# A change to a kernel

A Trainium2 kernel in raw Bass. Each change is traced through the code before it is run; then its result is given, and at the end why.

## The inputs

From the reference program:

~~~python
D_MODEL = 1024
BATCH = 1
SEQ = 256
DEPTH = 2
N_MIXERS = 2
MIX_WIDTH = 2 * D_MODEL
EPS = 1e-6
MEM_LEN = 256
MEM_HEADS = 4
MEM_WIDTH = MIX_WIDTH // 4
MEM_HEAD_DIM = MEM_WIDTH // MEM_HEADS
SSD_HEAD_DIM = 64
SSD_INNER = MIX_WIDTH - MEM_WIDTH
SSD_HEADS = SSD_INNER // SSD_HEAD_DIM
SSD_GROUPS = 4
SSD_HEADS_PER_GROUP = SSD_HEADS // SSD_GROUPS
SSD_STATE = 128
SSD_CONV = 4
SSD_CHUNK = 128
SSD_CONV_DIM = SSD_INNER + 2 * SSD_GROUPS * SSD_STATE
SSD_IN = SSD_INNER + SSD_CONV_DIM + SSD_HEADS + MEM_WIDTH
SB_HEAD_DIM = 128
SB_WIDTH = MIX_WIDTH - MEM_WIDTH
SB_HEADS = SB_WIDTH // SB_HEAD_DIM
SB_BLOCK = 128
SB_IN = 3 * SB_WIDTH + MEM_WIDTH
FFN_HIDDEN = ((-(-8 * D_MODEL // 3) + 255) // 256) * 256
N_SSD_LAYERS = (DEPTH + 1) // 2
N_SB_LAYERS = DEPTH // 2
kernel_name = "hybrid_ssd_stickbreak_memxattn_trunk"
~~~

The reference program's inputs, by name, type and shape:

~~~text
x: float32 [1, 256, 1024]
mem: float32 [1, 256, 1024]
mix_norm_g: float32 [2, 1024]
ffn_norm_g: float32 [2, 1024]
mem_norm_g: float32 [1024]
mem_w_kv: float32 [2, 1024, 1024]
mem_q_norm_g: float32 [2, 128]
mem_k_norm_g: float32 [2, 128]
ssd_w_in: float32 [1, 1024, 4632]
ssd_conv_w: float32 [1, 4, 2560]
ssd_conv_b: float32 [1, 2560]
ssd_dt_bias: float32 [1, 24]
ssd_a_log: float32 [1, 24]
ssd_d: float32 [1, 24]
ssd_norm_g: float32 [1, 1536]
ssd_w_out: float32 [1, 2048, 1024]
sb_w_in: float32 [1, 1024, 5120]
sb_q_norm_g: float32 [1, 128]
sb_k_norm_g: float32 [1, 128]
sb_w_out: float32 [1, 2048, 1024]
ffn_w_gate_up: float32 [2, 1024, 5632]
ffn_w_down: float32 [2, 2816, 1024]
~~~

## The kernel

This version passes the check below. Parts that the changes do not touch are left out, as marked.

~~~python
from contextlib import ExitStack
import concourse.bass as bass
from concourse import mybir
P = 128
SEQ, D, MEM = 256, 1024, 256
TOK = SEQ // P
KT = D // P
MIX = 2 * D
MEM_W = MIX // 4
MEM_HEADS = 4
INNER = MIX - MEM_W
GROUPS, STATE, HP = 4, 128, 64
HEADS = INNER // HP
HPG = HEADS // GROUPS
GW = INNER // GROUPS
CONV = 4
CONV_DIM = INNER + 2 * GROUPS * STATE
SB_HEADS = INNER // P
FFN = ((-(-8 * D // 3) + 255) // 256) * 256
EPS = 1e-6
FT = CONV_DIM // P
MT = MIX // P
HT = FFN // P
SCALE = float(P) ** -0.5
RING = 4
COLS = 512
UNIT_KT = 4
QM0 = INNER + CONV_DIM
DTQ = (HEADS + MEM_W) // 2
XB = INNER
IN0 = [("dtq0", QM0, DTQ), ("dtq1", QM0 + DTQ, DTQ),
       ("B", XB + INNER, COLS), ("C", XB + INNER + COLS, COLS),
       ("xs0", XB, COLS), ("xs1", XB + COLS, COLS), ("xs2", XB + 2 * COLS, COLS),
       ("km0", 0, COLS), ("vm0", MEM_W, COLS), ("km1", 0, COLS), ("vm1", MEM_W, COLS),
       ("z0", 0, COLS), ("z1", COLS, COLS), ("z2", 2 * COLS, COLS)]
IN1 = [("qm1", 3 * INNER, COLS)] + [(f"k{j}", INNER + j * COLS, COLS) for j in range(3)] + \
      [b for j in range(3) for b in ((f"q{j}", j * COLS, COLS), (f"v{j}", 2 * INNER + j * COLS, COLS))]
FFN_BLOCKS = FFN // 256
OUT0_ROWS = [12, 14, 0, 2, 4, 6, 8, 10]
OUT1_ROWS = [0, 2, 4, 6, 8, 10, 12, 14]
DOWN_ROWS = list(range(0, HT, 2))
U_IN0 = 0
U_OUT0 = U_IN0 + 2 * len(IN0)
U_FFN0 = U_OUT0 + len(OUT0_ROWS)
U_DOWN0 = U_FFN0 + 2 * FFN_BLOCKS
U_IN1 = U_DOWN0 + len(DOWN_ROWS)
U_OUT1 = U_IN1 + 2 * len(IN1)
U_FFN1 = U_OUT1 + len(OUT1_ROWS)
U_DOWN1 = U_FFN1 + 2 * FFN_BLOCKS
UNITS = U_DOWN1 + len(DOWN_ROWS)
U_SEG = 17
# ... lines 52 to 59 left out
PLAN = {u: [] for u in range(-1, UNITS)}
def _plan():
    def at(u, *steps):
        PLAN[u] += steps
    def block_end(name):
        names = [n for n, _, _ in IN0]
        if name in names:
            return U_IN0 + 2 * names.index(name) + 1
        return U_IN1 + 2 * [n for n, _, _ in IN1].index(name) + 1
    def input_transposes(u, p):
        at(u, *[("xT", p, t, h) for t in range(TOK) for h in range(2)])
# ... lines 71 to 95 left out
    at(17, ("xsn", 2, 0), ("xsn", 2, 1))
    at(17, ("hT", "km0", 0), ("hT", "km0", 1))
    gc = [(g, c) for g in range(GROUPS) for c in range(TOK)]
    for i in range(len(gc) + 2):
        if 1 <= i <= len(gc):
            at(U_SEG + i, ("seg", *gc[i - 1]))
        if i >= 2:
            g, c = gc[i - 2]
            at(U_SEG + i, ("yd", g, c))
            at(U_SEG + i, ("yo", g) if c else ("st", g))
    at(21, ("hT", "km1", 0), ("hT", "km1", 1))
    def memory_attention(l, u_scores, u_p0, u_o0, u_p1, u_o1):
        for u, (hp, t) in zip(u_scores, [(0, 0), (0, 1), (1, 0), (1, 1)]):
            at(u, ("sc", l, hp, t))
        at(u_p0, ("pT", l, 0), ("pT", l, 1))
        at(u_o0, ("mo", l, 0))
        at(u_p1, ("pT", l, 2), ("pT", l, 3))
        at(u_o1, ("mo", l, 1))
    at(26, ("gate", 0))
    memory_attention(0, (22, 23, 24, 25), 26, 27, 27, 27)
    at(27, ("gate", 1))
    at(28, *[("yT", j) for j in range(3)])
    at(29, *[("yT", j) for j in range(3, 6)])
    input_transposes(U_FFN0 - 1, 1)
    for l, u in ((0, U_FFN0), (1, U_FFN1)):
        for j in range(FFN_BLOCKS):
            at(u + 2 * j + 2, ("ffnT", l, j))
    input_transposes(U_IN1 - 1, 2)
    for n in ("qm1", "k0", "k1", "k2", "q0", "q1", "q2"):
        at(block_end(n) + 2, ("hT", n, 0), ("hT", n, 1))
    u = block_end("v0") + 1
    late = []
    for p in range(SB_HEADS // 2):
        a, b = 2 * p, 2 * p + 1
        at(u, ("z", a), ("z", b))
        at(u + 1, ("C", a), ("C", b))
        late += [(u + 2, ("O", a), ("O", b))]
        u += 2
    for step in late:
        at(*step)
    e = block_end("q2")
    memory_attention(1, (e, e, e + 2, e + 2), e + 4, e + 6, e + 7, e + 8)
    input_transposes(U_FFN1 - 1, 3)
_plan()
NO_BANK = ("gate", "silu", "seg")
USES = {s: i for i, s in enumerate(s for u in sorted(PLAN) for s in PLAN[u] if s[0] not in NO_BANK)}
NAT = {"qm0": ("hT", "qm0", 1), "B": ("xb", 0, 1), "C": ("xb", 1, 1), "xs0": ("xb", 2, 1),
       "xs1": ("xb", 3, 1), "xs2": ("xb", 4, 1), "km0": ("hT", "km0", 1), "km1": ("hT", "km1", 1)}
NAT.update({n: ("hT", n, 1) for n in ("qm1", "k0", "k1", "k2", "q0", "q1", "q2")})
NAT_ORDER = list(NAT)
HEAD_NORMS = [n for n in NAT_ORDER if n[0] in "kq"]
CONV_TILES = [12, 16, 0, 4, 8]
def trunk(nc, x, mem, mix_norm_g, ffn_norm_g, mem_norm_g, mem_w_kv, mem_q_norm_g, mem_k_norm_g,
          ssd_w_in, ssd_conv_w, ssd_conv_b, ssd_dt_bias, ssd_a_log, ssd_d, ssd_norm_g, ssd_w_out,
          sb_w_in, sb_q_norm_g, sb_k_norm_g, sb_w_out, ffn_w_gate_up, ffn_w_down, out):
    F, R, I32 = mybir.dt.float32, mybir.dt.float32r, mybir.dt.int32
    ACT, ALU, AX = mybir.ActivationFunctionType, mybir.AluOpType, mybir.AxisListType
    ctx = ExitStack()
    with ctx:
        def sb(name, shape, dt=F):
            return ctx.enter_context(nc.sbuf_tensor(name, shape, dt))
        def under(specs):
            guards = [nc.sbuf_tensor(*s) for s in specs]
            made = [g.__enter__() for g in guards]
            for g in reversed(guards):
                g.__exit__(None, None, None)
            return made
        UW = UNIT_KT * COLS
# ... lines 164 to 168 left out
        xr = sb("xr", [P, TOK, D])
# ... lines 170 to 176 left out
        ones = sb("ones", [P, P])
        ROWS_A, ROWS_B = 80 + 20 + 8, 16 + 12 + 6
        vrow = sb("vrow", [P, 3, P])
# ... lines 180 to 184 left out
        def cols(n):
            taken[0] += n
            return small[:, taken[0] - n:taken[0]]
        bias_b, alog_b, d_b = cols(HEADS), cols(HEADS), cols(HEADS)
# ... lines 189 to 203 left out
        bcT, xsT, bn, gm, xpad, xdte, seg = under(
            [("bcT", [P, 8, SEQ], F), ("xsT", [P, 4, SEQ], F), ("bn", [P, 4, P], F),
             ("gm", [P, GROUPS, 2, P], F), ("xpad", [P, 2, HPG, P], F), ("xdte", [P, GW], F),
             ("seg", [P, 2, HPG, P], F)])
# ... lines 208 to 210 left out
        zs = sb("zs", [P, TOK, INNER])
# ... lines 212 to 218 left out
        memn = zs[:, :, 0:D]
# ... lines 220 to 224 left out
        def qmT(l, h):
            return qmT0[:, h:h + 2, :] if l == 0 else hg[h // 2][:].rearrange("p (a b) t -> p a (b t)", a=2)
        acc = [[ctx.enter_context(nc.psum_tensor(f"acc{i}{j}", [P, COLS], F)) for j in range(2)]
               for i in range(2)]
        bank = [ctx.enter_context(nc.psum_tensor(f"bank{i}", [P, COLS], F)) for i in range(4)]
        cs_rows = nc.dram_tensor("cs_rows", (TOK * GROUPS, HPG * P), F, kind="Internal").ap()
        sems = {}
        def S(name):
            if name not in sems:
                sems[name] = ctx.enter_context(nc.semaphore(name))
            return sems[name]
        raw_landed = [S(f"raw_landed{i}") for i in range(RING)]
        hi_ready, lo_ready, unit_used = S("hi_ready"), S("lo_ready"), S("unit_used")
        acc_done = S("acc_done")
        acc_free = [S(f"acc_free{i}") for i in range(2)]
        bank_full = [S(f"bank_full{i}") for i in range(4)]
        bank_read = [S(f"bank_read{i}") for i in range(4)]
        def col_unit(w, c0, width, half):
            rows = w[half * UNIT_KT * P:(half + 1) * UNIT_KT * P, c0:c0 + width]
            return rows.rearrange("(t p) n -> p t n", p=P)
        def gate_up_unit(l, j, half):
            return [col_unit(ffn_w_gate_up[l], g * FFN + j * 256, 256, half) for g in range(2)]
        def row_unit(w, kt):
            return w[kt * P:(kt + 2) * P, :].rearrange("(t p) n -> p t n", p=P)
        SRC = []
# ... lines 250 to 259 left out
        LANDED = []
        for u, (src, _) in enumerate(SRC):
            LANDED.append((LANDED[u - RING] if u >= RING else 0) + 16 * (2 if isinstance(src, list) else 1))
        ENDS = {}
        for i, (name, _, width) in enumerate(IN0):
            ENDS[U_IN0 + 2 * i + 1] = ("block", A_IN0 + i, name, width)
        for i, (name, _, width) in enumerate(IN1):
# ... lines 267 to 277 left out
        def wait_acc(eng, u, j, rows_j=None):
            kind, a = ENDS[u][:2]
            if j == (3 if kind == "rows" else 1):
                eng.wait_ge(unit_used, u + 1)
            else:
                eng.wait_ge(acc_done, done_before[a] + j + 1)
        ROWS_AT = [A_OUT0, A_DOWN0, A_OUT1, A_DOWN1]
        MODE = {}
# ... lines 286 to 294 left out
        def wait_acc_read(eng, a, j):
            eng.wait_ge(acc_free[a % 2], col_free[a] - TOK + j + 1)
        def T(step):
            return bank[USES[step] % 4]
        def wait_full(eng, step):
            eng.wait_ge(bank_full[USES[step] % 4], USES[step] // 4 + 1)
        def wait_read(eng, step):
            eng.wait_ge(bank_read[USES[step] % 4], USES[step] // 4 + 1)
        def filled(step, ins):
            ins.then_inc(bank_full[USES[step] % 4], 1)
        def read(step, ins):
            ins.then_inc(bank_read[USES[step] % 4], 1)
        BLOCK_ACC = {n: A_IN0 + i for i, (n, _, _) in enumerate(IN0)}
        BLOCK_ACC.update({n: A_IN1 + i for i, (n, _, _) in enumerate(IN1)})
        def natb(name):
            return nat[NAT_ORDER.index(name) % 2]
        def each(ap, n):
            return ap.unsqueeze(2).broadcast_to([P, ap.shape[1], n])
        def whole(ap, k):
            return ap.unsqueeze(1).broadcast_to([P, k, ap.shape[1]])
        def heads_of(c, g, n=HPG, first=0):
            at = c * HEADS + g * HPG + first
            return slice(at, at + n)
        def conv_w(j, ft):
            return vcol[:, j * FT + ft:j * FT + ft + 1]
        def conv_b(ft):
            return vcol[:, 80 + ft:81 + ft]
        MIX_G = ROWS_A + ROWS_B
        XT_GAIN = [MIX_G, ROWS_A, MIX_G + KT, ROWS_A + KT, 100]
        NORM_G = ROWS_A + 16
        MQ, MK, SQ_, SK_ = ROWS_A + 28, ROWS_A + 30, ROWS_A + 32, ROWS_A + 33
        def xt_index(step):
            if step[0] == "memT":
                return 4 + 2 * step[1] + step[2]
            _, p, t, h = step
            return (0 if p == 0 else 4 + 4 * p) + 2 * t + h
        SC_ORDER = [(l, hp, t) for l in range(2) for hp in range(2) for t in range(TOK)]
        block = ctx.enter_context(nc.Block())
        @block.sync
        def _(sp):
            def small_loads():
                rows = [(0, 0, ssd_conv_w[0].rearrange("j (f p) -> (j f) p", p=P)),
                        (0, 80, ssd_conv_b[0].rearrange("(f p) -> f p", p=P)),
                        (0, 100, mem_norm_g.rearrange("(f p) -> f p", p=P)),
                        (1, 0, ffn_norm_g.rearrange("l (f p) -> (l f) p", p=P)),
                        (1, 16, ssd_norm_g[0].rearrange("(f p) -> f p", p=P)),
                        (1, 28, mem_q_norm_g), (1, 30, mem_k_norm_g), (1, 32, sb_q_norm_g), (1, 33, sb_k_norm_g)]
                for b, r, v in rows:
                    sp.dma_start(vrow[r:r + v.shape[0], b, :], v).then_inc(S("vectors_landed"), 16)
                for dst, v in ((bias_b, ssd_dt_bias), (alog_b, ssd_a_log), (d_b, ssd_d)):
                    sp.dma_start(dst, v.broadcast_to([P, HEADS])).then_inc(S("head_vectors_landed"), 16)
                for t in range(TOK):
                    sp.dma_start(memn[:, t, :], mem[0, t * P:(t + 1) * P, :]).then_inc(S("mem_landed"), 16)
            def cs_out():
                wait_read(sp, ("csT",))
                sp.dma_start(cs_rows.rearrange("k (h t) -> (k h) t", h=HPG),
                             vrow[0:TOK * HEADS, 2, :]).then_inc(S("cs_rows_written"), 16)
            def decays_in(i):
                g, c = i // TOK, i % TOK
                sp.wait_ge(S("cs_rows_written"), 16)
                if i >= 2:
                    wait_full(sp, ("yd", g - 1, c))
                k = c * GROUPS + g
                sp.dma_start(seg[:, i % 2].rearrange("p h t -> p (h t)"),
                             cs_rows[k:k + 1, :].broadcast_to([P, HPG * P])).then_inc(S(f"decays_landed{i % 2}"), 16)
            for u in range(UNITS):
                if u == 2:
                    sp.wait_ge(S("x_landed0"), 16)
                if u == RING:
                    small_loads()
                src, n = SRC[u]
                if u >= RING:
                    sp.wait_ge(unit_used, u - RING + 1)
                srcs = src if isinstance(src, list) else [src]
                dst = raw[u % RING][:, 0:n].rearrange("p (t g n) -> p t g n", t=srcs[0].shape[1], g=len(srcs))
                for g, part in enumerate(srcs):
                    sp.dma_start(dst[:, :, g, :], part).then_inc(raw_landed[u % RING], 16)
                if u == 4 + RING:
                    cs_out()
                if U_SEG <= u - RING < U_SEG + TOK * GROUPS:
                    decays_in(u - RING - U_SEG)
        @block.gpsimd
        def _(pool):
            made = [0]
            def link(ins):
                made[0] += 1
                ins.then_inc(S("pool_seq"), 1)
                pool.wait_ge(S("pool_seq"), made[0])
            link(nc.gpsimd.memset(ones[:], 1.0))
            for m, op, cm, step in ((ident, ALU.is_equal, 1, -1), (tle, ALU.is_ge, -1, 1),
                                    (tlt, ALU.is_gt, -1, 1), (tgt, ALU.is_gt, 1, -1)):
                nc.gpsimd.affine_select(out=m[:], in_=ones[:], compare_op=op, fill=0.0, base=0,
                                        pattern=[[step, P]], channel_multiplier=cm).then_inc(S("masks"), 1)
            nc.gpsimd.memset(xpad[:].rearrange("p c h n -> p (c h n)"), 0.0).then_inc(S("xpad_clear"), 1)
            pool.wait_ge(S("xpad_clear"), 1)
            def scan_inputs(g, c):
                if g == 0 and c == 0:
                    for j in range(3):
                        for t in range(TOK):
                            wait_read(pool, ("xsn", j, t))
                    pool.wait_ge(S("dtdte"), 1)
                if g:
                    wait_full(pool, ("yd", g - 1, c))
                xg = y[:, c, g * GW:(g + 1) * GW].rearrange("p (j e n) -> p j e n", e=2, n=HP)
                xp = xpad[:, c].rearrange("p (j e) n -> p j e n", e=2)
                dg = dt[:, heads_of(c, g)].rearrange("p (j e) -> p j e", e=2)
                for e in range(2):
                    last = nc.gpsimd.tensor_tensor(xp[:, :, e, e * HP:(e + 1) * HP], xg[:, :, e, :],
                                                   each(dg[:, :, e], HP), ALU.mult)
                last.then_inc(S("xpad"), 1)
                if c == 0:
                    if g:
                        wait_full(pool, ("st", g - 1))
                    nc.gpsimd.tensor_tensor(xdte[:].rearrange("p (h n) -> p h n", n=HP),
                                            y[:, 0, g * GW:(g + 1) * GW].rearrange("p (h n) -> p h n", n=HP),
                                            each(dte[:, heads_of(0, g)], HP), ALU.mult).then_inc(S("xdte"), 1)
                pool.wait_ge(S("xpad"), 2 * g + c + 1)
                pool.wait_ge(S("xdte"), g + 1)
                yg = y[:, c, g * GW:(g + 1) * GW].rearrange("p (h n) -> p h n", n=HP)
                nc.gpsimd.tensor_tensor(yg, yg, each(d_b[:, heads_of(0, g)], HP), ALU.mult).then_inc(S("skip"), 1)
            def diag_mask(buf, s):
                v = buf[:, s].rearrange("p (b t) -> p b t", t=P)[:, 0:3:2, :]
                return nc.gpsimd.tensor_tensor(v, v, whole(tlt[:], 2), ALU.mult)
            for u in range(-1, UNITS):
                for step in PLAN[u]:
                    kind = step[0]
                    if kind == "seg":
                        scan_inputs(step[1], step[2])
                    elif kind == "yo":
                        g = step[1]
                        wait_read(pool, ("yd", g, 1))
                        wait_read(pool, step)
                        yg = y[:, 1, g * GW:(g + 1) * GW]
                        nc.gpsimd.tensor_tensor(yg, yg, yoff[:], ALU.add).then_inc(S("y_whole"), 1)
                    elif kind == "z":
                        wait_read(pool, step)
                        diag_mask(spb, step[1] % 2).then_inc(S("sp_masked"), 1)
                    elif kind == "C":
                        pool.wait_ge(S("w_exp"), step[1] + 1)
                        diag_mask(lsb, step[1] % 4).then_inc(S("w_masked"), 1)
        @block.scalar
        def _(act):
            made = [0]
            def link(ins):
                made[0] += 1
                ins.then_inc(S("act_seq"), 1)
                act.wait_ge(S("act_seq"), made[0])
            def f(out_, in_, func=ACT.Copy, **k):
                return nc.scalar.activation(out_, in_, func, **k)
            act.dma_start(vrow[0:16, 2, :], mix_norm_g.rearrange("l (f p) -> (l f) p", p=P)).then_inc(S("gain_landed"), 16)
            for t in range(TOK):
                act.dma_start(xr[:, t, :], x[0, t * P:(t + 1) * P, :]).then_inc(S(f"x_landed{t}"), 16)
            act.preload_act_table_set("natural_log_exp_and_others")
            split_at = [0]
            def split_to(u):
                while split_at[0] < min(u, UNITS):
                    v = split_at[0]
                    n = SRC[v][1]
                    act.wait_ge(raw_landed[v % RING], LANDED[v])
                    f(hi[v % RING][:, 0:n], raw[v % RING][:, 0:n]).then_inc(hi_ready, 1)
                    split_at[0] += 1
            ssq_sums = [0]
            def sum_squares(p, src):
                i = ssq_sums[0]
                for t in range(TOK):
                    f(sq[:], src[:, t, :], ACT.Square, accum_out=ssq_x[:, t:t + 1]).then_inc(S("x_ssq"), 1)
                    act.wait_ge(S("x_ssq"), TOK * i + t + 1)
                ssq_sums[0] += 1
# ... lines 463 to 499 left out
            def dt_scan():
                act.wait_ge(S("dt_biased"), 1)
                link(f(dta, dtv, ACT.Abs))
                link(f(dta, dta, ACT.Exp, scale=-1.0))
                f(dta, dta, ACT.Ln, bias=1.0).then_inc(S("dt_log"), 1)
                act.wait_ge(S("head_vectors_landed"), 48)
                f(alog_b, alog_b, ACT.Exp).then_inc(S("dt_log"), 1)
            def step_xT(step):
                i = xt_index(step)
                mem_ = step[0] == "memT"
                t, h = step[-2:]
                dst = (mT_hi if mem_ else aT_hi)[:, 4 * h:4 * h + 4, t * P:(t + 1) * P]
                act.wait_ge(S("hg"), i + 1)
                f(dst, hg[i % 2][:]).then_inc(S("aT_hi"), 1)
            def conv_first(i, h):
                step, n = ("xb", i, h), 2 * i + h
                ft = CONV_TILES[i] + 2 * h
                wait_full(act, step)
                if n >= 2:
                    act.wait_ge(S("conv_silu"), n - 1)
                for q in range(2):
                    last = f(conv[n % 2][:, q, :], T(step)[:, q * SEQ:(q + 1) * SEQ], ACT.Identity,
                             scale=conv_w(3, ft + q), bias=conv_b(ft + q))
                last.then_inc(S("conv_first"), 1)
            def conv_silu(i, h):
                wait_read(act, ("xb", i, h))
                if i >= 3 and h == 0:
                    wait_full(act, ("xsn", i - 3, 1))
                dst = bcT[:, 4 * i + 2 * h:4 * i + 2 * h + 2, :] if i < 2 else xsT[:, 2 * h:2 * h + 2, :]
                f(dst, conv[h][:], ACT.Silu).then_inc(S("conv_silu"), 1)
            def steps(step):
                kind = step[0]
                if kind in ("xT", "memT"):
                    step_xT(step)
                elif kind == "cs":
                    wait_read(act, step)
                    f(dte, dte, ACT.Exp).then_inc(S("cs_exp"), 1)
                    f(ecs, cs[:, HEADS:2 * HEADS], ACT.Exp).then_inc(S("cs_exp"), 1)
                elif kind == "hT":
                    _, name, h = step
# ... lines 540 to 562 left out
                elif kind == "seg":
                    i = 2 * step[1] + step[2]
                    act.wait_ge(S("seg_diff"), i + 1)
                    s = seg[:, i % 2].rearrange("p h l -> p (h l)")
                    f(s, s, ACT.Exp).then_inc(S("seg_exp"), 1)
                elif kind == "st":
                    g = step[1]
                    wait_full(act, step)
                    if g:
                        wait_full(act, ("yo", g - 1))
                    read(step, f(state[:], T(step)[:, 0:GW]))
                elif kind == "gate":
                    half = step[1]
                    s = slice(0, 2 * COLS) if half == 0 else slice(2 * COLS, INNER)
                    for t in range(TOK):
                        f(zs[:, t, s], zs[:, t, s], ACT.Silu).then_inc(S("z_silu"), 1)
                    for g in (2 * half, 2 * half + 1):
                        act.wait_ge(S("gated"), g + 1)
                        for t in range(TOK):
                            at = 4 * half + 2 * t + g % 2
                            f(sq[:, 0:GW], y[:, t, g * GW:(g + 1) * GW], ACT.Square,
                              accum_out=ssqy[:, at:at + 1]).then_inc(S("y_ssq"), 1)
                            act.wait_ge(S("y_ssq"), TOK * g + t + 1)
                elif kind == "yT":
                    j = step[1]
                    wait_full(act, step)
# ... lines 589 to 603 left out
                elif kind == "pT":
                    _, l, h = step
                    wait_full(act, step)
                    if h >= 2:
                        wait_full(act, ("mo", l, 0))
                    read(step, f(pmT[l][:, h % 2].rearrange("p m t -> p (m t)"), T(step)[:]))
                elif kind == "mo":
# ... lines 611 to 640 left out
            for u in range(-1, UNITS):
                if ("xT", 0, 0, 0) in PLAN[u] or u in ENDS and ENDS[u][0] == "rows":
                    if u == UNITS - 1:
                        break
                    for t in range(TOK):
                        split_to(u + 2 + t)
                        for step in PLAN[u]:
                            if step[0] == "xT" and step[2] == t:
                                steps(step)
                    split_to(u + 4)
                    if u == -1:
                        for t in range(TOK):
                            act.wait_ge(S(f"x_landed{t}"), 16)
                        sum_squares(0, xr)
                    else:
                        i = ENDS[u][2]
                        act.wait_ge(S("x_added"), 4 * (i + 1))
                        sum_squares(i + 1, xr)
                    if u in (U_FFN0 - 1, U_FFN1 - 1):
                        act.preload_act_table_set("silu_and_others")
                    continue
                split_to(u + 3)
                if u in ENDS:
                    kind, a = ENDS[u][:2]
                    if kind == "block":
                        end_block(u, a, *ENDS[u][2:])
                        if ENDS[u][2] == "dtq0":
                            dt_scan()
                    elif kind == "ffn":
                        l, j = ENDS[u][2:]
                        if j == 0:
                            act.wait_ge(S("rstd"), 3 + 2 * l)
                        for t in range(TOK):
                            wait_acc(act, u, t)
                            f(sg[:, j % 2, t, :], acc[a % 2][t][:, 0:256], ACT.Silu,
                              scale=rstd_x[2 * l + 1][:, t:t + 1]).then_inc(S("gate_silu"), 1)
                for step in PLAN[u]:
                    steps(step)
                if u == 3:
                    act.wait_ge(S("mem_landed"), 32)
                    sum_squares(4, memn)
            for t in range(TOK):
                for h in range(2):
                    act.wait_ge(S("x_added"), 13 + 2 * t + h)
                    c = slice(h * COLS, (h + 1) * COLS)
                    act.dma_start(out[0, t * P:(t + 1) * P, c], xr[:, t, c]).then_inc(S("out_written"), 16)
            act.wait_ge(S("out_written"), 64)
        @block.vector
        def _(dve):
            made = [0]
            def link(ins):
                made[0] += 1
                ins.then_inc(S("dve_seq"), 1)
                dve.wait_ge(S("dve_seq"), made[0])
            v = nc.vector
            split_at = [0]
            def split_to(u):
                while split_at[0] < min(u, UNITS):
                    w = split_at[0]
                    n = SRC[w][1]
                    dve.wait_ge(hi_ready, w + 1)
                    v.tensor_tensor(lo[w % RING][:, 0:n], raw[w % RING][:, 0:n],
                                    hi[w % RING][:, 0:n].bitcast(F), ALU.subtract).then_inc(lo_ready, 1)
                    split_at[0] += 1
            def rsqrt(dst, ssq, n, count, done, nth):
                a, h, t = v8[:, 0:n], h8[:, 0:n], t8[:, 0:n]
                link(v.tensor_scalar(a, ssq, 1.0 / count, EPS, ALU.mult, ALU.add))
# ... lines 708 to 718 left out
            def row_norm(p, i):
                dve.wait_ge(S("x_ssq"), TOK * i)
                rsqrt(rstd_x[p], ssq_x, 2, D, S("rstd"), i)
            def input_tile(first):
# ... lines 723 to 729 left out
                for h, step in enumerate(halves):
                    sl = (slice(None), slice(4 * h, 4 * h + 4), slice(t * P, (t + 1) * P))
                    dve.wait_ge(S("aT_hi"), xt_index(step) + 1)
                    read(step, v.tensor_tensor((mT_lo if mem_ else aT_lo)[sl], hg[h][:],
                                               (mT_hi if mem_ else aT_hi)[sl].bitcast(F), ALU.subtract))
            def steps(step):
                kind = step[0]
                if kind == "par" and step[1] == 0:
# ... lines 738 to 748 left out
                elif kind == "cs":
# ... lines 750 to 752 left out
                    dve.wait_ge(S("cs_exp"), 2)
                    v.tensor_tensor(dte, dte, dt[:, 0:HEADS], ALU.mult).then_inc(S("dtdte"), 1)
                elif kind == "xb":
                    _, i, h = step
# ... lines 757 to 804 left out
                elif kind == "gate":
                    half = step[1]
                    dve.wait_ge(S("z_silu"), TOK * (half + 1))
                    dve.wait_ge(S("y_whole"), 2 * half + 2)
                    for g in (2 * half, 2 * half + 1):
                        s = slice(g * GW, (g + 1) * GW)
                        v.tensor_tensor(y[:, :, s], y[:, :, s], zs[:, :, s], ALU.mult).then_inc(S("gated"), 1)
                    dve.wait_ge(S("y_ssq"), TOK * 2 * (half + 1))
                    ryh = ry[:, 4 * half:4 * half + 4]
                    rsqrt(ryh, ssqy[:, 4 * half:4 * half + 4], 4, GW, S("y_rstd"), half + 1)
# ... lines 815 to 838 left out
                elif kind == "mo":
                    _, l, hp = step
                    dve.wait_ge(S("mo_hi"), 2 * l + hp + 1)
                    s = slice(12 + 2 * hp, 14 + 2 * hp)
                    read(step, v.tensor_tensor(oT_lo[l][:, s, :].rearrange("p h t -> p (h t)"), T(step)[:],
# ... lines 844 to 871 left out
            def head_norm(name):
                i = HEAD_NORMS.index(name)
                dve.wait_ge(S("squares"), i + 1)
                link(v.reduce_sum(ssq8, sq[:].rearrange("p (h n) -> p h n", n=P), axis=AX.X))
                rsqrt(r8, ssq8, 8, P, S("head_rstd"), i + 1)
                b = natb(name)[:].rearrange("p t (h n) -> p (t h) n", n=P)
                v.tensor_tensor(b, b, each(r8, P), ALU.mult).then_inc(S("nat_normed"), 1)
            for u in range(-1, UNITS):
                rows = u in ENDS and ENDS[u][0] == "rows"
                if u == -1 or rows:
# ... lines 882 to 885 left out
                    for t in range(TOK):
                        for h in range(2 if rows else 0):
                            wait_acc(dve, u, 2 * t + h)
                            xs_ = xr[:, t, h * COLS:(h + 1) * COLS]
                            v.tensor_tensor(xs_, acc[(ENDS[u][1] + t) % 2][h][:], xs_,
                                            ALU.add).then_inc(S("x_added"), 1)
                        split_to(u + 2 + t)
                        if u < UNITS - 1:
                            input_tile(("xT", i, t, 0))
                    if u < UNITS - 1:
                        split_to(u + 4)
                        row_norm(i, i + 2 if i else 1)
                    continue
                split_to(u + 3)
                if u in ENDS:
                    kind, a = ENDS[u][:2]
                    name = ENDS[u][2]
                    if kind == "block" and name == "dtq0":
                        dve.wait_ge(S("head_vectors_landed"), 48)
                        for t in range(TOK):
                            wait_acc_read(dve, a, t)
                        b2 = dtv.rearrange("p (t h) -> p t h", t=TOK)
                        v.tensor_tensor(b2, b2, whole(bias_b, TOK), ALU.add).then_inc(S("dt_biased"), 1)
                        dve.wait_ge(S("dt_log"), 2)
                        link(v.scalar_tensor_tensor(dt, dtv, 0.0, dta, ALU.max, ALU.add))
                        v.scalar_tensor_tensor(da.rearrange("p (t h) -> p t h", t=TOK),
                                               dt.rearrange("p (t h) -> p t h", t=TOK), -1.0,
                                               whole(alog_b, TOK), ALU.mult, ALU.mult).then_inc(S("da"), 1)
                    elif kind == "block" and (name in HEAD_NORMS or name == "dtq1"):
                        head_norm("qm0" if name == "dtq1" else name)
                    elif kind == "ffn":
                        l, j = ENDS[u][2:]
                        n = FFN_BLOCKS * l + j
                        if j >= 2:
                            wait_full(dve, ("ffnT", l, j - 2))
                        for t in range(TOK):
                            dve.wait_ge(S("gate_silu"), TOK * n + t + 1)
                            v.scalar_tensor_tensor(un[:, j % 2, t, :], acc[a % 2][t][:, 256:512],
                                                   rstd_x[2 * l + 1][:, t:t + 1], sg[:, j % 2, t, :],
                                                   ALU.mult, ALU.mult).then_inc(acc_free[a % 2], 1)
                for step in PLAN[u]:
                    steps(step)
                if u == 3:
                    row_norm(4, 2)
        @block.tensor
        def _(pe):
            mm = nc.tensor.matmul
            def begin(step):
                i = USES[step]
                if i >= 4:
                    pe.wait_ge(bank_read[i % 4], i // 4)
                return bank[i % 4]
            def tr(dst, src):
                return nc.tensor.transpose(dst, src, ident[:])
            def products(ps, stat_hi, stat_lo, mov_hi, mov_lo, first, last):
                mm(ps, stat_hi, mov_lo, start=first, stop=False)
                mm(ps, stat_hi, mov_hi, start=False, stop=False)
                return mm(ps, stat_lo, mov_hi, start=False, stop=last)
            def wait_acc_free(a, j):
                b = a - 2
                if b < 0:
                    return
                if b in MODE:
                    _, i, t = MODE[b]
                    pe.wait_ge(S("x_added"), 4 * i + 2 * t + j + 1)
                else:
                    wait_acc_read(pe, b, j)
            def col_products(u, a, half, t, width, act_hi, act_lo):
                s = u % RING
                pe.wait_ge(lo_ready, u + 1)
                if half == 0:
                    wait_acc_free(a, t)
                for k in range(UNIT_KT):
                    kt = half * UNIT_KT + k
                    tt, w = slice(t * P, (t + 1) * P), slice(k * width, (k + 1) * width)
                    last = products(acc[a % 2][t][:, 0:width], act_hi[:, kt, tt], act_lo[:, kt, tt],
                                    hi[s][:, w], lo[s][:, w], kt == 0, kt == KT - 1)
                return last
# ... lines 964 to 976 left out
            def steps(step):
# ... lines 978 to 981 left out
                if kind == "par" and step[1] == 0:
                    pe.wait_ge(S("gain_landed"), 16)
                    pe.wait_ge(S("masks"), 4)
                    last = nc.tensor.transpose(b[:, 0:16], vrow[0:16, 2, :], ident[0:16, 0:16])
                elif kind == "par":
                    pe.wait_ge(S("vectors_landed"), 144)
                    pe.wait_ge(S("masks"), 4)
                    nc.tensor.transpose(b[:, 0:ROWS_A], vrow[0:ROWS_A, 0, :], ident[0:ROWS_A, 0:ROWS_A])
                    last = nc.tensor.transpose(b[:, P:P + ROWS_B], vrow[0:ROWS_B, 1, :], ident[0:ROWS_B, 0:ROWS_B])
                elif kind == "xT":
                    _, p, t, h = step
                    if p == 0:
                        pe.wait_ge(S(f"x_landed{t}"), 16)
                    else:
                        pe.wait_ge(S("x_added"), 4 * (p - 1) + 2 * t + h + 1)
                    for k in range(4):
                        last = tr(b[:, k * P:(k + 1) * P], xr[:, t, (4 * h + k) * P:(4 * h + k + 1) * P])
                elif kind == "memT":
                    _, t, h = step
                    pe.wait_ge(S("mem_landed"), 32)
                    for k in range(4):
                        last = tr(b[:, k * P:(k + 1) * P], memn[:, t, (4 * h + k) * P:(4 * h + k + 1) * P])
                elif kind == "cs":
                    pe.wait_ge(S("da"), 1)
                    mm(b[:, 0:2 * HEADS], tle[:], da, start=True, stop=True)
                    last = mm(b[:, 2 * HEADS:3 * HEADS], ones[:], da[:, 0:HEADS], start=True, stop=True)
                elif kind == "csT":
# ... lines 1009 to 1017 left out
                elif kind == "xb":
                    _, i, h = step
                    name = ["B", "C", "xs0", "xs1", "xs2"][i]
                    wait_acc_read_all(BLOCK_ACC[name])
                    for q in range(2):
                        for t in range(TOK):
# ... lines 1024 to 1067 left out
                elif kind == "sc":
                    _, l, hp, t = step
                    for h in range(2):
                        wait_read(pe, ("hT", f"km{l}", h))
                        wait_read(pe, ("hT", f"qm{l}", h))
                    for h in range(2):
                        hh = 2 * hp + h
# ... lines 1075 to 1083 left out
                elif kind == "mo":
                    _, l, hp = step
                    wait_acc_read_all(BLOCK_ACC[f"vm{l}"])
                    for h in range(2):
                        wait_read(pe, ("pT", l, 2 * hp + h))
                    for h in range(2):
                        c0 = (2 * hp + h) * P
# ... lines 1091 to 1099 left out
                elif kind == "z":
                    h = step[1]
                    for n in ("k", "q"):
                        wait_read(pe, ("hT", f"{n}{h // 4}", h % 4 // 2))
                    mm(b[:, 0:SEQ], kT[:, h, 0:P], qT[:, h, :], start=True, stop=True)
                    last = mm(b[:, SEQ:SEQ + P], kT[:, h, P:SEQ], qT[:, h, P:SEQ], start=True, stop=True)
# ... lines 1106 to 1112 left out
                elif kind == "O":
# ... lines 1114 to 1116 left out
                    if h % 4 == 0:
                        wait_acc_read_all(BLOCK_ACC[f"v{h // 4}"])
                    mm(b[:, 0:SEQ], vn[:, 0, h * P:(h + 1) * P], w[:, 0:SEQ], start=True, stop=False)
                    last = mm(b[:, P:SEQ], vn[:, 1, h * P:(h + 1) * P], w[:, SEQ:SEQ + P], start=False, stop=True)
                filled(step, last)
            def wait_acc_read_all(a):
                for t in range(TOK):
                    wait_acc_read(pe, a, t)
            def inputs_ready(p, t):
                for h in range(2):
                    wait_read(pe, ("memT", t, h) if p == 4 else ("xT", p, t, h))
            def column_phase(u0, a0, p, widths, memory=()):
                for i, width in enumerate(widths):
                    u, a = u0 + 2 * i, a0 + i
                    operand = (mT_hi, mT_lo) if i in memory else (aT_hi, aT_lo)
                    if i == 0:
                        inputs_ready(p, 0)
                        col_products(u, a, 0, 0, width, *operand)
                        for h in range(2):
                            steps(("xT", p, 1, h))
                        col_products(u + 1, a, 1, 0, width, *operand).then_inc(acc_done, 1)
                        inputs_ready(p, 1)
                        col_products(u, a, 0, 1, width, *operand).then_inc(unit_used, 1)
                        for step in PLAN[u]:
                            steps(step)
                        col_products(u + 1, a, 1, 1, width, *operand).then_inc(unit_used, 1)
                        for step in PLAN[u + 1]:
                            steps(step)
                        continue
                    if memory and i == min(memory):
                        for t in range(TOK):
                            inputs_ready(4, t)
                    for half in range(2):
                        last = col_products(u + half, a, half, 0, width, *operand)
                        if half == 1:
                            last.then_inc(acc_done, 1)
                        col_products(u + half, a, half, 1, width, *operand).then_inc(unit_used, 1)
                        for step in PLAN[u + half]:
                            steps(step)
            def row_phase(u0, a0, p, rows, needs, act_hi, act_lo):
                def part(i, t):
                    return row_products(u0 + i, a0, rows[i], t, i == 0, i == len(rows) - 1, act_hi, act_lo)
                n = len(rows)
                for i in range(n - 2):
                    for step in needs(rows[i]):
                        wait_read(pe, step)
                    part(i, 0)
                    part(i, 1).then_inc(unit_used, 1)
                    for step in PLAN[u0 + i]:
                        steps(step)
                for i in (n - 2, n - 1):
                    for step in needs(rows[i]):
                        wait_read(pe, step)
                    part(i, 0)
                part(n - 2, 1).then_inc(unit_used, 1)
                for h in range(2 if p else 0):
                    steps(("xT", p, 0, h))
                part(n - 1, 1).then_inc(unit_used, 1)
            for step in PLAN[-1]:
                if step[:1] + step[2:3] != ("xT", 1):
                    steps(step)
            column_phase(U_IN0, A_IN0, 0, [b[2] for b in IN0], [i for i, b in enumerate(IN0) if b[0][1:2] == "m"])
            row_phase(U_OUT0, A_OUT0, 1, OUT0_ROWS,
                      lambda kt: [("mo", 0, (kt - 12) // 2)] if kt >= 12 else [("yT", kt // 2)], oT_hi0, oT_lo0)
            column_phase(U_FFN0, A_FFN0, 1, [COLS] * FFN_BLOCKS)
            row_phase(U_DOWN0, A_DOWN0, 2, DOWN_ROWS, lambda kt: [("ffnT", 0, kt // 2)], uT_hi, uT_lo)
            column_phase(U_IN1, A_IN1, 2, [b[2] for b in IN1])
            row_phase(U_OUT1, A_OUT1, 3, OUT1_ROWS,
                      lambda kt: [("mo", 1, (kt - 12) // 2)] if kt >= 12 else [("O", kt), ("O", kt + 1)],
                      oT_hi1, oT_lo1)
            column_phase(U_FFN1, A_FFN1, 3, [COLS] * FFN_BLOCKS)
            row_phase(U_DOWN1, A_DOWN1, None, DOWN_ROWS, lambda kt: [("ffnT", 1, kt // 2)], uT_hi, uT_lo)
_INS = ["x", "mem", "mix_norm_g", "ffn_norm_g", "mem_norm_g", "mem_w_kv", "mem_q_norm_g", "mem_k_norm_g",
        "ssd_w_in", "ssd_conv_w", "ssd_conv_b", "ssd_dt_bias", "ssd_a_log", "ssd_d", "ssd_norm_g", "ssd_w_out",
        "sb_w_in", "sb_q_norm_g", "sb_k_norm_g", "sb_w_out", "ffn_w_gate_up", "ffn_w_down"]
def kernel(**inputs):
# ... lines 1193 to 1197 left out
    for name in _INS:
        a = np.ascontiguousarray(inputs[name])
        arrays[f"in_{name}"] = a
        args.append(nc.dram_tensor(f"in_{name}", a.shape, mybir.dt.from_np(a.dtype), kind="ExternalInput").ap())
    out = nc.dram_tensor("out", (1, SEQ, D), mybir.dt.float32, kind="ExternalOutput").ap()
# ... lines 1203 to 1205 left out
~~~

## The check

Each version is built for the chip and then run in the instruction-level simulator with its race detector on. The run must end, and the outputs must be finite and agree with the reference within bounds. A version can fail by a data race, a semaphore race, a deadlock, NaN or inf, wrong values, a read of memory that it has not written, or a refusal by the build. The simulator fills memory that was never written with NaN and refuses most reads of bytes that still belong to an earlier tile. The race detector takes semaphore waits and drains, with what follows from them, as order. Queue order serves between TensorE's matmuls and transposes, except in the row-tile case below; on another engine it does not order a compute instruction's write after an earlier compute instruction's read, whatever the distance. It also counts as data races, when nothing orders them, two engines on one PSUM bank and 32-partition quadrant, reads included; two matmuls from different row tiles of one tiling mode into one bank and quadrant; and two Pool instructions in which different Q7 cores both read or both write the same 16 partitions, the cores being counted from each operand's start partition. A wait on an engine's compute instruction covers its earlier compute instructions. Most reads of SBUF or PSUM bytes last written under another tensor's name are refused, padding included.

## Change 1, to the kernel above

~~~diff
--- before.py
+++ after.py
@@ -36,7 +36,7 @@
 IN1 = [("qm1", 3 * INNER, COLS)] + [(f"k{j}", INNER + j * COLS, COLS) for j in range(3)] + \
       [b for j in range(3) for b in ((f"q{j}", j * COLS, COLS), (f"v{j}", 2 * INNER + j * COLS, COLS))]
 FFN_BLOCKS = FFN // 256
-OUT0_ROWS = [12, 14, 0, 2, 4, 6, 8, 10]
+OUT0_ROWS = [12, 0, 14, 2, 4, 6, 8, 10]
 OUT1_ROWS = [0, 2, 4, 6, 8, 10, 12, 14]
 DOWN_ROWS = list(range(0, HT, 2))
 U_IN0 = 0
@@ -103,19 +103,19 @@
             g, c = gc[i - 2]
             at(U_SEG + i, ("yd", g, c))
             at(U_SEG + i, ("yo", g) if c else ("st", g))
-    at(21, ("hT", "km1", 0), ("hT", "km1", 1))
-    def memory_attention(l, u_scores, u_p0, u_o0, u_p1, u_o1):
+    def memory_attention(l, u_scores, u_p, u_o):
         for u, (hp, t) in zip(u_scores, [(0, 0), (0, 1), (1, 0), (1, 1)]):
             at(u, ("sc", l, hp, t))
-        at(u_p0, ("pT", l, 0), ("pT", l, 1))
-        at(u_o0, ("mo", l, 0))
-        at(u_p1, ("pT", l, 2), ("pT", l, 3))
-        at(u_o1, ("mo", l, 1))
+        for hp in range(2):
+            for h in (2 * hp, 2 * hp + 1):
+                at(u_p[h], ("pT", l, h))
+            at(u_o[hp], ("mo", l, hp))
+    memory_attention(0, (21, 22, 23, 24), (23, 24, 26, 27), (26, 28))
     at(26, ("gate", 0))
-    memory_attention(0, (22, 23, 24, 25), 26, 27, 27, 27)
-    at(27, ("gate", 1))
-    at(28, *[("yT", j) for j in range(3)])
+    at(27, ("yT", 0), ("yT", 1), ("gate", 1))
+    at(28, ("yT", 2))
     at(29, *[("yT", j) for j in range(3, 6)])
+    at(30, ("hT", "km1", 0), ("hT", "km1", 1))
     input_transposes(U_FFN0 - 1, 1)
     for l, u in ((0, U_FFN0), (1, U_FFN1)):
         for j in range(FFN_BLOCKS):
@@ -134,10 +134,11 @@
     for step in late:
         at(*step)
     e = block_end("q2")
-    memory_attention(1, (e, e, e + 2, e + 2), e + 4, e + 6, e + 7, e + 8)
+    memory_attention(1, (e, e, e + 2, e + 2), (e + 4, e + 4, e + 7, e + 7), (e + 6, e + 8))
     input_transposes(U_FFN1 - 1, 3)
 _plan()
 NO_BANK = ("gate", "silu", "seg")
+EARLY = ("seg",)
 USES = {s: i for i, s in enumerate(s for u in sorted(PLAN) for s in PLAN[u] if s[0] not in NO_BANK)}
 NAT = {"qm0": ("hT", "qm0", 1), "B": ("xb", 0, 1), "C": ("xb", 1, 1), "xs0": ("xb", 2, 1),
        "xs1": ("xb", 3, 1), "xs2": ("xb", 4, 1), "km0": ("hT", "km0", 1), "km1": ("hT", "km1", 1)}
@@ -332,19 +333,10 @@
         block = ctx.enter_context(nc.Block())
         @block.sync
         def _(sp):
-            def small_loads():
-                rows = [(0, 0, ssd_conv_w[0].rearrange("j (f p) -> (j f) p", p=P)),
-                        (0, 80, ssd_conv_b[0].rearrange("(f p) -> f p", p=P)),
-                        (0, 100, mem_norm_g.rearrange("(f p) -> f p", p=P)),
-                        (1, 0, ffn_norm_g.rearrange("l (f p) -> (l f) p", p=P)),
-                        (1, 16, ssd_norm_g[0].rearrange("(f p) -> f p", p=P)),
-                        (1, 28, mem_q_norm_g), (1, 30, mem_k_norm_g), (1, 32, sb_q_norm_g), (1, 33, sb_k_norm_g)]
-                for b, r, v in rows:
-                    sp.dma_start(vrow[r:r + v.shape[0], b, :], v).then_inc(S("vectors_landed"), 16)
-                for dst, v in ((bias_b, ssd_dt_bias), (alog_b, ssd_a_log), (d_b, ssd_d)):
-                    sp.dma_start(dst, v.broadcast_to([P, HEADS])).then_inc(S("head_vectors_landed"), 16)
-                for t in range(TOK):
-                    sp.dma_start(memn[:, t, :], mem[0, t * P:(t + 1) * P, :]).then_inc(S("mem_landed"), 16)
+            def x_in(t):
+                for h in range(2):
+                    c = slice(h * COLS, (h + 1) * COLS)
+                    sp.dma_start(xr[:, t, c], x[0, t * P:(t + 1) * P, c]).then_inc(S(f"x_landed{t}{h}"), 16)
             def cs_out():
                 wait_read(sp, ("csT",))
                 sp.dma_start(cs_rows.rearrange("k (h t) -> (k h) t", h=HPG),
@@ -358,10 +350,11 @@
                 sp.dma_start(seg[:, i % 2].rearrange("p h t -> p (h t)"),
                              cs_rows[k:k + 1, :].broadcast_to([P, HPG * P])).then_inc(S(f"decays_landed{i % 2}"), 16)
             for u in range(UNITS):
-                if u == 2:
-                    sp.wait_ge(S("x_landed0"), 16)
+                if u in (0, 2):
+                    x_in(u // 2)
                 if u == RING:
-                    small_loads()
+                    for t in range(TOK):
+                        sp.dma_start(memn[:, t, :], mem[0, t * P:(t + 1) * P, :]).then_inc(S("mem_landed"), 16)
                 src, n = SRC[u]
                 if u >= RING:
                     sp.wait_ge(unit_used, u - RING + 1)
@@ -375,16 +368,22 @@
                     decays_in(u - RING - U_SEG)
         @block.gpsimd
         def _(pool):
-            made = [0]
-            def link(ins):
-                made[0] += 1
-                ins.then_inc(S("pool_seq"), 1)
-                pool.wait_ge(S("pool_seq"), made[0])
-            link(nc.gpsimd.memset(ones[:], 1.0))
+            nc.gpsimd.memset(ones[:], 1.0).then_inc(S("ones_made"), 1)
+            pool.wait_ge(S("ones_made"), 1)
             for m, op, cm, step in ((ident, ALU.is_equal, 1, -1), (tle, ALU.is_ge, -1, 1),
                                     (tlt, ALU.is_gt, -1, 1), (tgt, ALU.is_gt, 1, -1)):
                 nc.gpsimd.affine_select(out=m[:], in_=ones[:], compare_op=op, fill=0.0, base=0,
                                         pattern=[[step, P]], channel_multiplier=cm).then_inc(S("masks"), 1)
+            rows = [(0, 0, ssd_conv_w[0].rearrange("j (f p) -> (j f) p", p=P)),
+                    (0, 80, ssd_conv_b[0].rearrange("(f p) -> f p", p=P)),
+                    (0, 100, mem_norm_g.rearrange("(f p) -> f p", p=P)),
+                    (1, 0, ffn_norm_g.rearrange("l (f p) -> (l f) p", p=P)),
+                    (1, 16, ssd_norm_g[0].rearrange("(f p) -> f p", p=P)),
+                    (1, 28, mem_q_norm_g), (1, 30, mem_k_norm_g), (1, 32, sb_q_norm_g), (1, 33, sb_k_norm_g)]
+            for b, r, v in rows:
+                pool.dma_start(vrow[r:r + v.shape[0], b, :], v).then_inc(S("vectors_landed"), 16)
+            for dst, v in ((bias_b, ssd_dt_bias), (alog_b, ssd_a_log), (d_b, ssd_d)):
+                pool.dma_start(dst, v.broadcast_to([P, HEADS])).then_inc(S("head_vectors_landed"), 16)
             nc.gpsimd.memset(xpad[:].rearrange("p c h n -> p (c h n)"), 0.0).then_inc(S("xpad_clear"), 1)
             pool.wait_ge(S("xpad_clear"), 1)
             def scan_inputs(g, c):
@@ -442,8 +441,6 @@
             def f(out_, in_, func=ACT.Copy, **k):
                 return nc.scalar.activation(out_, in_, func, **k)
             act.dma_start(vrow[0:16, 2, :], mix_norm_g.rearrange("l (f p) -> (l f) p", p=P)).then_inc(S("gain_landed"), 16)
-            for t in range(TOK):
-                act.dma_start(xr[:, t, :], x[0, t * P:(t + 1) * P, :]).then_inc(S(f"x_landed{t}"), 16)
             act.preload_act_table_set("natural_log_exp_and_others")
             split_at = [0]
             def split_to(u):
@@ -574,6 +571,8 @@
                 elif kind == "gate":
                     half = step[1]
                     s = slice(0, 2 * COLS) if half == 0 else slice(2 * COLS, INNER)
+                    for name in (("z0", "z1"), ("z2",))[half]:
+                        wait_acc_read(act, BLOCK_ACC[name], 1)
                     for t in range(TOK):
                         f(zs[:, t, s], zs[:, t, s], ACT.Silu).then_inc(S("z_silu"), 1)
                     for g in (2 * half, 2 * half + 1):
@@ -650,7 +649,8 @@
                     split_to(u + 4)
                     if u == -1:
                         for t in range(TOK):
-                            act.wait_ge(S(f"x_landed{t}"), 16)
+                            for h in range(2):
+                                act.wait_ge(S(f"x_landed{t}{h}"), 16)
                         sum_squares(0, xr)
                     else:
                         i = ENDS[u][2]
@@ -660,6 +660,9 @@
                         act.preload_act_table_set("silu_and_others")
                     continue
                 split_to(u + 3)
+                for step in PLAN[u]:
+                    if step[0] in EARLY:
+                        steps(step)
                 if u in ENDS:
                     kind, a = ENDS[u][:2]
                     if kind == "block":
@@ -675,7 +678,8 @@
                             f(sg[:, j % 2, t, :], acc[a % 2][t][:, 0:256], ACT.Silu,
                               scale=rstd_x[2 * l + 1][:, t:t + 1]).then_inc(S("gate_silu"), 1)
                 for step in PLAN[u]:
-                    steps(step)
+                    if step[0] not in EARLY:
+                        steps(step)
                 if u == 3:
                     act.wait_ge(S("mem_landed"), 32)
                     sum_squares(4, memn)
@@ -897,6 +901,9 @@
                         row_norm(i, i + 2 if i else 1)
                     continue
                 split_to(u + 3)
+                for step in PLAN[u]:
+                    if step[0] in EARLY:
+                        steps(step)
                 if u in ENDS:
                     kind, a = ENDS[u][:2]
                     name = ENDS[u][2]
@@ -924,7 +931,8 @@
                                                    rstd_x[2 * l + 1][:, t:t + 1], sg[:, j % 2, t, :],
                                                    ALU.mult, ALU.mult).then_inc(acc_free[a % 2], 1)
                 for step in PLAN[u]:
-                    steps(step)
+                    if step[0] not in EARLY:
+                        steps(step)
                 if u == 3:
                     row_norm(4, 2)
         @block.tensor
@@ -991,7 +999,7 @@
                 elif kind == "xT":
                     _, p, t, h = step
                     if p == 0:
-                        pe.wait_ge(S(f"x_landed{t}"), 16)
+                        pe.wait_ge(S(f"x_landed{t}{h}"), 16)
                     else:
                         pe.wait_ge(S("x_added"), 4 * (p - 1) + 2 * t + h + 1)
                     for k in range(4):
@@ -1172,9 +1180,15 @@
                 for h in range(2 if p else 0):
                     steps(("xT", p, 0, h))
                 part(n - 1, 1).then_inc(unit_used, 1)
+            def keep_warm(n):
+                for _ in range(n):
+                    mm(bank[3][:, 0:P], ones[:], ones[:], start=True, stop=True)
+            pe.wait_ge(S("ones_made"), 1)
+            keep_warm(12)
             for step in PLAN[-1]:
                 if step[:1] + step[2:3] != ("xT", 1):
                     steps(step)
+            keep_warm(10)
             column_phase(U_IN0, A_IN0, 0, [b[2] for b in IN0], [i for i, b in enumerate(IN0) if b[0][1:2] == "m"])
             row_phase(U_OUT0, A_OUT0, 1, OUT0_ROWS,
                       lambda kt: [("mo", 0, (kt - 12) // 2)] if kt >= 12 else [("yT", kt // 2)], oT_hi0, oT_lo0)
~~~

### Trace

1. Hunks in order.
- `OUT0_ROWS` becomes `[12, 0, 14, 2, 4, 6, 8, 10]`: units 28 to 35.
- `_plan`: layer 0 scores move to 21-24, `pT` to 23, 24, 26, 27, `mo` to 26 and 28; `yT` 0 and 1 go to 27, `yT` 2 stays at 28, `km1` transposes go from 21 to 30. Bank numbers in `USES` shift.
- Layer 1 call is rewritten for the new signature; `EARLY` is added.
- SP: `small_loads` goes; `x_in` loads `xr` by halves on `x_landed{t}{h}`; `memn` loads stay at u == 4.
- Pool: `pool_seq` becomes `ones_made`; twelve small loads are issued here.
- ACT: x loads go; gates gain `acc_free` waits; `sum_squares` waits on four semaphores; `seg` runs before the block end.
- DVE: `seg` early too.
- PE: `xT` waits by half; `keep_warm` writes `bank[3]`.

2. Input x. `x_in(0)` runs at u = 0 and `x_in(1)` at u = 2, before any `unit_used` wait. Each of four semaphores gets one +16. PE transposes columns `(4h+k)*P`, so h = 0 covers 0..511 and h = 1 covers 512..1023, exactly the halves loaded. ACT reads all of `xr` after four waits. DVE adds into `xr` only after `wait_acc` in the row phase, behind PE work that needed every `xT`. The removed SP wait on `x_landed0` only delayed weight loads; `raw` slots 2 and 3 have no earlier owner.

3. Small vectors. Can a wait be short? Nine loads into `vrow` give 144, three broadcasts give 48; the waits are 144 and 48. Rows in block 0 are 80+20+8 = 108 = `ROWS_A`; block 1 has 16+12+2+2+1+1 = 34 = `ROWS_B`. Block 2 is still loaded by ACT. Each wait asks for the full sum, so the Trainium skill's warning in "DMA: Bandwidth & Descriptors" about partial counts on a shared semaphore does not bite. Plain fp32 loads without cast are legal from the Pool queue. Nobody else writes these bytes in the printed lines.

4. Masks on Pool: `memset(ones)` increments `ones_made`, Pool waits for 1, then the four `affine_select`. `link` has no other use in this block. The later `xpad` memset touches another tensor and has its own wait.

5. `keep_warm`. The first call follows `pe.wait_ge(S("ones_made"), 1)`, so `ones` holds data. Output `bank[3][:, 0:P]`, 128 fp32 columns, is within a bank; start and stop are both set. Does it meet a reader of bank 3? Before the first call no step has filled a bank. The second call follows the PLAN[-1] steps except those with t = 1. If the order is par 0, xT(0,0,0), xT(0,0,1), xT(0,1,0), xT(0,1,1), the uses are 0, 1, 2, 3, 4: bank 3 first belongs to xT(0,1,0), issued inside `column_phase` afterwards. If par 0 came after the four, bank 3 would belong to xT(0,1,1), also later. Only two other steps before the t = 0 pair would put one of them on bank 3. The PLAN[-1] lines are left out (partly left out: `_plan`), so that arrangement is neither shown nor excluded. A later transpose overwrites its columns, and TensorE write order covers the pair.

6. Scores and probabilities, layer 0. PLAN[21] has sc(0,0,0), 22 sc(0,0,1), 23 sc(0,1,0) then `pT` 0, 24 sc(0,1,1) then `pT` 1. `pT` 0 and 1 need heads of hp = 0, whose scores are at 21 and 22, earlier on every engine. sc waits for `km0` (17) and `qm0`, not `km1`. Could hp = 1 scores overwrite unread hp = 0 probabilities? The old plan held all four scores before any `pT`, so they had to coexist. Are the memory operands still being read when scores begin? `vm1` is block 10, units 20 and 21; its products precede the PLAN[21] steps on PE, and the evacuation waits on that PE work.

7. `pT` and `mo`. PLAN[26] appends in order yd(3,1), yo 3, mo(0,0), pT 2, gate 0. ACT on pT 2 does `wait_full(act, ("mo", l, 0))`; PE issues mo(0,0) before pT 2, having waited for reads of pT 0 and 1 done at 23 and 24. No cycle. PLAN[27] is pT 3, yT 0, yT 1, gate 1; PLAN[28] is mo(0,1), yT 2. `mo` 1 waits for pT 2 and 3, at 26 and 27. `vm0` is block 8, ended at 17.

8. `yT` before gate 1. yT 0..2 cover columns 0..767, two groups of 384, which is what gate 0 handles. DVE gate 0 waits `z_silu` 2, `y_whole` 2 and `y_ssq` 4; all come from ACT and Pool by position 26. Is PE's wait for yT 0 met before gate 1? Its line is left out; if it counted both halves PE would stall while DVE sat at yT 0 ahead of gate 1. The arithmetic of six `yT` over two halves fits a wait per half or group, and no printed line asks for more.

9. Gate waits. z0, z1, z2 are blocks 11, 12, 13, ending at units 23, 25, 27. The wait with j = 1 is for `col_free[a] - 2 + 2`. Gate 0 at 26 follows both ends; gate 1 sits in the steps of 27, after the block end of 27 on ACT. The added waits can therefore be met, and order the copies into `zs` before the in-place Silu.

10. Row phase. i = 0 takes kt 12 and mo(0,0), read at 26; i = 1 takes kt 0 and yT 0 from 27; i = 2 takes kt 14 and mo(0,1), which PE issued in PLAN[28] after i = 0; i = 3 needs yT 1, i = 4 yT 2 (28), i = 5..7 yT 3..5 (29). Each need is issued before its wait. The source list for units 28-35 is left out; `row_products` receives `rows[i]` from the same changed constant.

11. Early `seg`. Seg k is at unit 18+k, yd k at 19+k. Decays k go out at SP u = 21+k after `unit_used` 18+k and, for k >= 2, after yd k-2 is full, which PE issues in unit 17+k. DVE and ACT reach seg k after `split_to(21+k)`. First trip: u = 18, decays 0 need unit 17. Middle: k = 3, u = 21, needs yd 1 from unit 20. Last: k = 7, u = 25, needs yd 5 from unit 24. None needs the block end of the same unit. ACT waits `seg_diff`, raised by DVE's own early step, so both engines meet in the same position. At u = 19 DVE then does `head_norm("km1")`, waiting for `squares` that ACT makes after its early seg; no reverse wait appears.

12. `km1` at 30. It keeps `nat[1]` (index 7) until then. The next owner of that slot is `k0` (index 9), whose block is in IN1 beyond unit 60, after `NAT["km1"]`. Its relative order among `hT` steps is unchanged: qm0, km0, km1, qm1. `sc` of layer 1 comes much later. Row unit 30 runs PLAN[30] on all engines, since only units 34 and 35 of this phase omit normal steps on PE.

13. Banks. All waits are derived from `USES`, and `begin` requires the read four uses back, which lies at an earlier position for each reader. Full and read counts stay monotone. Layer 1's `pT` and `mo` lists equal the old ones.

14. Weighing. No printed line yields a failure. The riskiest new access is the second `keep_warm` on `bank[3]`, closed by the `!= ("xT", 1)` filter together with the order that puts bank 3 on a t = 1 transpose; then the early yT 0, whose PE wait is unseen. A pass is forecast.

Verdict before the run: it passes the check (chance of passing: 80 in 100).

### Result

The version passed the check.

## Why change 1 passed

A near version failed with a data race:

~~~text
RaceCondition: Single-core race (core 0)
READ(zs) without proper synchronization with prior op WRITE(zs) which is Activation instruction #152, but this READ is only synchronized with Activation instructions through #150.
Prior Instruction I-850 : ACT Activation wait:S[acc_done]>=14 out=[dt.float32@zs_set+1024:[[3072, 128], [1, 512]]] in=[dt.float32@acc10_set:[[512, 128], [1, 512]], 0, dt.float32@small_set+362:[[480, 128], [1, 1]], 0] func=ActivationFunctionType.Copy  update:S[acc_free1]++1
[cut]
~~~

From that version to this one:

~~~diff
--- before.py
+++ after.py
@@ -572,4 +572,6 @@
                     half = step[1]
                     s = slice(0, 2 * COLS) if half == 0 else slice(2 * COLS, INNER)
+                    for name in (("z0", "z1"), ("z2",))[half]:
+                        wait_acc_read(act, BLOCK_ACC[name], 1)
                     for t in range(TOK):
                         f(zs[:, t, s], zs[:, t, s], ACT.Silu).then_inc(S("z_silu"), 1)
~~~

The easiest break was `zs` in the second gate. At unit 27 ACT copies block `z2` into `zs`, then runs `f(zs[:, t, s], zs[:, t, s], ACT.Silu)` in place. ACT program order alone does not satisfy the detector: its message demands synchronization through Activation #152.

That message pins the write. The reading instruction is cut from it; the repair, which adds a wait just before the Silu, points to the Silu. `acc_done>=14` and `acc10` fit block 13, t = 0. Offset 1024 is where `slice(2 * COLS, INNER)` starts. The write ends with `update:S[acc_free1]++1`.

In the old plan unit 27 ended with pT 2, pT 3, mo 1, gate 1. PE's mo 1 waits for ACT's reads of both pT, issued after the z2 copies. ACT's own wait for mo 1, in left-out lines, likely carried that order to the Silu. Change 1 moves `mo` 1 to 28 and puts `pT` 3, `yT` 0, `yT` 1 before the gate, so that chain is gone.

The added `wait_acc_read(act, BLOCK_ACC[name], 1)` waits for `col_free[a]` on `acc_free[1]`, covering both t copies of z2. For gate 0 it covers z0 and z1. The near version lacks exactly these two lines. The rule comes from the message and the check's terms; the Trainium skill's page "VectorE: DVE Perf Modes" measures stale same-engine reads without a semaphore, ScalarE accumulator outputs among them.

On a chip. No chip run of this version is shown, and a pass in the simulator leaves that open.

The trace in hindsight. Step 9 decided it: it found that the waits order the copies into `zs` before the Silu. It did not see that moving `mo` 1 removed the old chain, and step 14 ranked `keep_warm` as riskiest instead.

Step 3 is false in "Nobody else writes these bytes in the printed lines": `f(alog_b, alog_b, ACT.Exp)` writes `alog_b`, after a wait for 48. Step 5 is false in "Only two other steps before the t = 0 pair": three would also put xT(0,0,0) on bank 3.

Step 5 rested on left-out `PLAN[-1]` lines and step 8 on the left-out PE wait for `yT`. The pass settles both doubts for the simulator.

To carry over. When steps are moved in a plan between an engine's write and its later in-place read, check which semaphore chain ordered that pair before, and whether a wait still covers the writer's last instruction.
